# A change to a kernel

A Trainium2 kernel in Tile for eight cores. Each change is traced through the code before it is run; then its result is given, and at the end why.

## The inputs

From the reference program:

~~~python
D_MODEL = 1024
BATCH = 1
SEQ = 1024
DEPTH = 2
N_A_LAYERS = DEPTH // 2
N_B_LAYERS = DEPTH - N_A_LAYERS
MLSTM_HEADS = 8
MLSTM_QK_DIM = D_MODEL // 2 // MLSTM_HEADS
MLSTM_V_DIM = D_MODEL // MLSTM_HEADS
MLSTM_CHUNK = 64
MLSTM_SPLITS = [MLSTM_HEADS * MLSTM_QK_DIM, MLSTM_HEADS * MLSTM_QK_DIM, MLSTM_HEADS * MLSTM_V_DIM,
                MLSTM_HEADS * MLSTM_V_DIM, MLSTM_HEADS, MLSTM_HEADS]
MLSTM_IN = sum(MLSTM_SPLITS)
FOX_HEADS = 16
FOX_HEAD_DIM = D_MODEL // FOX_HEADS
FOX_BLOCK = 128
D_FF = 2816
CONV_WIDTH = 3
EPS = 1e-6
kernel_name = 'hybrid_mlstm_fox_yoco_trunk'
_drawn_inputs = setup_float32
def setup_float32(seed: int = 0) -> dict:
    key = jax.random.key(0)
    ks = jax.random.split(key, 24)
    D, H = D_MODEL, MLSTM_HEADS
    f32 = jnp.float32
    def nrm(k, shape, scale):
        return jax.random.normal(k, shape, f32) * scale
    def gain(k, shape):
        return 1.0 + 0.05 * jax.random.normal(k, shape, f32)
    x = jax.random.normal(ks[0], (BATCH, SEQ, D), f32)
    norm_mix_pre = gain(ks[1], (DEPTH, D))
    norm_mix_post = gain(ks[2], (DEPTH, D))
    norm_ffn_pre = gain(ks[3], (DEPTH, D))
    norm_ffn_post = gain(ks[4], (DEPTH, D))
    mlstm_w_in = nrm(ks[5], (N_A_LAYERS, D, MLSTM_IN), D ** -0.5)
    mlstm_b_gate = jnp.concatenate([
        nrm(ks[6], (N_A_LAYERS, H), 0.1),
        jax.random.uniform(ks[7], (N_A_LAYERS, H), f32, minval=3.0, maxval=6.0)], axis=-1)
    mlstm_norm = gain(ks[8], (N_A_LAYERS, H * MLSTM_V_DIM))
    mlstm_w_out = nrm(ks[9], (N_A_LAYERS, H * MLSTM_V_DIM, D), (H * MLSTM_V_DIM) ** -0.5)
    kv_norm = gain(ks[10], (D,))
    kv_w = nrm(ks[11], (D, 2 * D + FOX_HEADS), D ** -0.5)
    kv_b_f = jax.random.uniform(ks[12], (FOX_HEADS,), f32, minval=1.0, maxval=6.0)
    fox_w_qg = nrm(ks[13], (N_B_LAYERS, D, 2 * D), D ** -0.5)
    fox_w_out = nrm(ks[14], (N_B_LAYERS, D, D), D ** -0.5)
    ffn_w_up = nrm(ks[15], (DEPTH, D, 2 * D_FF), D ** -0.5)
    ffn_conv_w = nrm(ks[16], (DEPTH, CONV_WIDTH, 2 * D_FF), CONV_WIDTH ** -0.5)
    ffn_conv_b = nrm(ks[17], (DEPTH, 2 * D_FF), 0.02)
    ffn_w_down = nrm(ks[18], (DEPTH, D_FF, D), D_FF ** -0.5)
    return {'x': x, 'norm_mix_pre': norm_mix_pre, 'norm_mix_post': norm_mix_post,
            'norm_ffn_pre': norm_ffn_pre, 'norm_ffn_post': norm_ffn_post,
            'mlstm_w_in': mlstm_w_in, 'mlstm_b_gate': mlstm_b_gate, 'mlstm_norm': mlstm_norm,
            'mlstm_w_out': mlstm_w_out, 'kv_norm': kv_norm, 'kv_w': kv_w, 'kv_b_f': kv_b_f,
            'fox_w_qg': fox_w_qg, 'fox_w_out': fox_w_out, 'ffn_w_up': ffn_w_up,
            'ffn_conv_w': ffn_conv_w, 'ffn_conv_b': ffn_conv_b, 'ffn_w_down': ffn_w_down}
def setup_float32(seed=0):
    import zlib
    import numpy as np
    out = dict(_drawn_inputs(seed))
    spreads = {}
    factors = {}
    for name, (base, spread) in spreads.items():
        noise = np.random.default_rng([zlib.crc32(name.encode()), seed]).standard_normal(out[name].shape)
        drawn = base * np.exp(spread * noise) if base else spread * noise
        out[name] = __import__('jax').numpy.asarray(drawn.astype(out[name].dtype))
    for name, factor in factors.items():
        out[name] = (out[name] * factor).astype(out[name].dtype)
    return out
def setup_inputs():
    return {k: jnp.asarray(v).astype(jnp.bfloat16) for k, v in setup_float32(0).items()}
~~~

## The kernel

This version passes the check below. Parts that the changes do not touch are left out, as marked.

~~~python
from contextlib import ExitStack
from concourse import bass, mybir
from concourse.replica_groups import get_cc_xor_peer_info
F32 = mybir.dt.float32
BF = mybir.dt.bfloat16
ACT = mybir.ActivationFunctionType
ALU = mybir.AluOpType
AX = mybir.AxisListType
G8 = [list(range(8))]
EPS = 1e-6
D = 1024
NEG = -1.0e30
SEGS = ((0, 352), (352, 400), (752, 272))
LAST = len(SEGS) - 1
NCH = 11
def input_shard_spec():
    c8 = ("core_a", "core_b", "hbm")
    return {"x": (None, c8, None), "mlstm_norm": (None, c8)}
def kernel(tc, ins, outs):
    nc = tc.nc
    pid = nc.partition_id()
    V, A, P, T, Y = nc.vector, nc.scalar, nc.gpsimd, nc.tensor, nc.sync
    sync_dep = mybir.DependencyInfo(mybir.DependencyClass.Sync, mybir.DependencyReason.DATA)
    with ExitStack() as es:
# ... lines 25 to 29 left out
        tmp = es.enter_context(tc.sbuf_pool(name="tmp", bufs=2))
        sml = es.enter_context(tc.sbuf_pool(name="sml", bufs=2))
        es.enter_context(tc.manual_schedule())
        mmp = es.enter_context(tc.psum_pool(name="mmp", bufs=1))
        tpp = es.enter_context(tc.psum_pool(name="tpp", bufs=2))
        turn_of = {"mm": 0, "lo": 0, "hi": 0}
        def mm_tile(name, k=None):
            if k is None:
                k = turn_of["mm"]
            turn_of["mm"] = k + 1
            return mmp.tile([128, 1024], F32, name=f"{name}_{k}", offset=4096 * (k % 3))
        def bank(name, which):
            k = turn_of[which]
            turn_of[which] += 1
            return mmp.tile([128, 512], F32, name=f"{name}_{which}{k}", offset=2048 * (k % 3 + (3 if which == "hi" else 0)))
        def tp_tile(shape, dt, name):
            return tpp.tile(shape, dt, name=name, tag="tp")
        def rtile(shape, dt, name, off):
            return reg.tile(shape, dt, name=name, tag=name, offset=off)
        def r2tile(shape, dt, name, off):
            return rg2.tile(shape, dt, name=name, tag=name, offset=off)
        def after(inst, *deps):
            for d in deps:
                if d is not None:
                    tc.add_manual_dep(inst.ins, d.ins.name, sync_dep, reason="dma_gate")
            return inst
        A.preload_act_table_set("natural_log_exp_and_others")
        x_sb = cst.tile([128, D], BF, name="x_sb")
        Y.dma_start(out=x_sb[:], in_=ins["x"][0])
        nrow = cst.tile([40, 128], BF, name="nrow")
        A.dma_start(out=nrow[0:16, :], in_=ins["norm_mix_pre"].rearrange("l (k p) -> (l k) p", p=128))
        win = wts.tile([128, 8, 384], BF, name="win", tag="wqk")
        w_in = ins["mlstm_w_in"][0].rearrange("(k p) c -> p k c", p=128)
        wg = rtile([128, 8, 16], BF, "wg", 40960)
        A.dma_start(out=wg[:], in_=w_in[:, :, 3072:3088])
        bgb = cst.tile([128, 16], BF, name="bgb")
        A.dma_start(out=bgb[:], in_=ins["mlstm_b_gate"][0:1, :].partition_broadcast(128))
        Y.dma_start(out=win[:, :, 0:64], in_=w_in[:, :, bass.ds(pid * 64, 64)])
        Y.dma_start(out=win[:, :, 64:128], in_=w_in[:, :, bass.ds(pid * 64 + 512, 64)])
        Y.dma_start(out=win[:, :, 128:256], in_=w_in[:, :, bass.ds(pid * 128 + 1024, 128)])
        Y.dma_start(out=nrow[16:32, :], in_=ins["norm_ffn_pre"].rearrange("l (k p) -> (l k) p", p=128))
        Y.dma_start(out=nrow[32:40, :], in_=ins["kv_norm"].rearrange("(k p) -> k p", p=128))
        mnw = cst.tile([128, 128], BF, name="mnw")
        Y.dma_start(out=mnw[:], in_=ins["mlstm_norm"][0:1, :].partition_broadcast(128))
        wz = cst.tile([128, 256], BF, name="wz")
        V.memset(wz[:], 1.0)
        ones = cst.tile([128, 128], F32, name="ones")
        V.memset(ones[:], 1.0)
        idf = cst.tile([128, 128], F32, name="idf")
        P.affine_select(idf[:], ones[:], pattern=[[-1, 128]], compare_op=ALU.is_equal, fill=0.0, base=0, channel_multiplier=1)
        idb = cst.tile([128, 128], BF, name="idb")
        V.tensor_copy(idb[:], idf[:])
        mhalf = cst.tile([128, 8], F32, name="mhalf")
        V.memset(mhalf[:], -0.5)
        def rstd(src, name):
            r = sml.tile([128, src.shape[-1]], F32, name=name)
            P.tensor_tensor(r[:], src, mhalf[:, 0 : src.shape[-1]], ALU.pow)
            return r
        def diag(r, name, r2=None):
            d = tmp.tile([128, 128], BF, name=name, tag=name)
            if r2 is None:
                V.tensor_scalar(d[:], idb[:], r, None, ALU.mult)
            else:
                V.tensor_scalar(d[:], idb[:], r, r2, ALU.mult, ALU.mult)
            return d
        def junk():
            return tmp.tile([128, 512], BF, name="jk", tag="jk", bufs=1)
        def warm(n, src=None):
            w = mmp.tile([128, 512], F32, name="warm", offset=10240)
            m = 512 if src is None else 256
            for _ in range(n):
                T.matmul(w[:, 0:m], idb[:] if src is None else src[:, 0:128], x_sb[:, 0:512] if src is None else src[:], start=True, stop=True)
        warm(8, wz)
        def stats(proj, wb, name, xres=None):
            st = sml.tile([128, 3, 5], F32, name="st")
            V.memset(st[:, :, LAST + 1 :], 0.0)
            V.memset(st[:, 0, 4:5], EPS)
            yw = act.tile([128, D], BF, name=name + "yw", tag="yw")
            ys = {}
            def y_sq(q):
                n = SEGS[q][1]
                A.activation(junk()[:, 0:n], ys[q], ACT.Square, scale=1.0 / 32, accum_out=st[:, 0, q : q + 1])
            def y_w(q):
                sl = slice(SEGS[q][0], sum(SEGS[q]))
                V.tensor_tensor(yw[:, sl], ys[q], wb[:, sl], ALU.mult)
            def yw_sq(q):
                c, n = SEGS[q]
                if xres is not None:
                    A.activation(junk()[:, 0:n], yw[:, c : c + n], ACT.Square, scale=1.0 / 32, accum_out=st[:, 1, q : q + 1])
            def yw_x(q):
                c, n = SEGS[q]
                if xres is not None:
                    jv = tmp.tile([128, 400], BF, name="jv", tag="jv", bufs=1)
                    V.tensor_tensor_reduce(jv[:, 0:n], yw[:, c : c + n], xres[:, c : c + n], 2.0 / D, 0.0, ALU.mult, ALU.add, st[:, 2, q : q + 1])
            for q in range(LAST + 1):
                ys[q] = proj(q)
                if q < LAST:
                    y_sq(q)
                    y_w(q)
                    if q:
                        yw_sq(q - 1)
                    if q < LAST - 1:
                        yw_x(q)
            sm = sml.tile([128, 3], F32, name="sm")
            if xres is None:
                y_sq(LAST)
                V.tensor_reduce(sm[:, 0:1], st[:, 0:1, :], AX.X, ALU.add)
                y_w(LAST)
            else:
                y_w(LAST)
                yw_sq(LAST - 1)
                y_sq(LAST)
                yw_x(LAST - 1)
                yw_sq(LAST)
                yw_x(LAST)
                V.tensor_reduce(sm[:], st[:], AX.X, ALU.add)
            return yw, sm
        def turned(xb, dB, yw=None, dA=None):
            hps = [tp_tile([128, 4, 128], F32, "hps") for _ in range(2)]
            for kt in range(8):
                sl = slice(kt * 128, kt * 128 + 128)
                o = hps[kt // 4][:, kt % 4, :]
                T.matmul(o, xb[:, sl], dB[:], start=True, stop=yw is None)
                if yw is not None:
                    T.matmul(o, yw[:, sl], dA[:], start=False, stop=True)
            return hps
        def post(proj, xres, xb, s0, wb, name, hook=None):
            yw, sm = stats(proj, wb, name, xres)
            warm(14)
            r = rstd(sm[:, 0:1], "r1")
            u = sml.tile([128, 1], F32, name="u")
            V.reciprocal(u[:], sm[:, 0:1])
            V.scalar_tensor_tensor(u[:], u[:], sm[:, 1:2], s0, ALU.mult, ALU.add)
            if hook:
                hook[0]()
            s1 = sml.tile([128, 1], F32, name="s1")
            V.scalar_tensor_tensor(s1[:], sm[:, 2:3], r[:], u[:], ALU.mult, ALU.add)
            t1 = sml.tile([128, 1], F32, name="t1")
            V.tensor_scalar(t1[:], s1[:], 0.0, EPS, ALU.max, ALU.add)
            r2 = rstd(t1[:], "r2")
            if hook:
                hook[1]()
            dB = diag(r2[:], "dB")
            dA = diag(r[:], "dA", r2[:])
            if hook:
                hook[2]()
            return r, yw, s1, turned(xb, dB, yw, dA)
        def update(r, yw, xres, name):
            x1 = xres if name != "a" else act.tile([128, D], F32, name=name + "x", tag="xr")
            x1b = act.tile([128, D], BF, name=name + "xb", tag="xb")
            V.scalar_tensor_tensor(x1[:], yw[:], r[:], xres[:], ALU.mult, ALU.add)
            A.copy(x1b[:], x1[:])
            return x1, x1b
        mixA = cst.tile([128, 8, 128], BF, name="mixA")
        hal = act.tile([128, 9, 16], BF, name="hal")
        V.memset(hal[:, 0:1, :], 0.0)
        def enter_layer(*more):
            blk = ExitStack()
            halls = [rtile([128, 8, 256], BF, f"hall{p}", p * 4096) for p in range(4)]
            cc = blk.enter_context(
                tc.collective(replica_groups=G8, shared_outs=[*(h[:] for h in halls), mixA[:], hal[:, 1:9, :], *more], sems=6 + len(more))
            )
            return blk, cc, halls
        own = []
        def gather(hps, wcol, cc, halls):
            srcs = [r2tile([128, 256], BF, f"hs{p}", 512 * p) for p in range(4)]
            own.append(srcs)
            if wcol is None:
                for p in range(2):
                    A.copy(srcs[p][:], hps[0][:, 2 * p : 2 * p + 2, :])
                    V.tensor_copy(srcs[2 + p][:], hps[1][:, 2 * p : 2 * p + 2, :])
            else:
                for p in range(2):
                    for q in range(2):
                        kt = 2 * p + q
                        A.activation(
                            srcs[p][:, q * 128 : q * 128 + 128], hps[0][:, kt, :], ACT.Copy, scale=ncol[:, wcol + kt : wcol + kt + 1]
                        )
                    V.tensor_tensor(
                        srcs[2 + p][:].rearrange("p (k t) -> p k t", k=2),
                        hps[1][:, 2 * p : 2 * p + 2, :],
                        ncol[:, wcol + 4 + 2 * p : wcol + 6 + 2 * p].unsqueeze(2).broadcast_to([128, 2, 128]),
                        ALU.mult,
                    )
            def send(*ps):
                incs = [cc.remote_dma_broadcast_einops(halls[p][:], srcs[p][:], remote_sem=cc.sems[p], repeat="R p f -> S p R f") for p in ps]
                for p, n in zip(ps, incs):
                    cc.wait_inc(cc.sems[p], n, acquire=[halls[p][:]])
            return halls, send
        def hrhs(halls, kt, hf):
            o = (kt % 2) * 128
            return halls[kt // 2][:, 4 * hf : 4 * hf + 4, o : o + 128]
        def hlhs(halls, kt, r):
            o = (kt % 2) * 128
            return halls[kt // 2][:, r, o : o + 128]
        def a2a(src, cc):
            n = cc.remote_dma_broadcast_einops(mixA[:], src, remote_sem=cc.sems[4], rearrange="R p S f -> S p R f")
            cc.wait_inc(cc.sems[4], n, acquire=[mixA[:]])
        def out_proj(mixA, wo, then=None):
            def seg(q):
                c, n = SEGS[q]
                y = mmp.tile([128, 512], F32, name=f"yo{q}", offset=2048 * q)
                for r in range(8):
                    m = T.matmul(y[:, 0:n], mixA[:, r, :], wo[:, r, c : c + n], start=r == 0, stop=r == 7)
                if q == 0 and then:
                    then(m)
                return y[:, 0:n]
            return seg
        def log_sigmoid(z, n, name, out=None):
            az = sml.tile([128, n], F32, name=name + "az")
            V.scalar_tensor_tensor(az[:], z, -1.0, z, ALU.mult, ALU.min)
            e = sml.tile([128, n], F32, name=name + "e")
            A.activation(e[:], az[:], ACT.Exp)
            A.activation(e[:], e[:], ACT.Ln, bias=ones[:, 0:1])
            lf = sml.tile([128, n], F32, name=name + "lf")
            V.scalar_tensor_tensor(lf[:] if out is None else out, z, 0.0, e[:], ALU.min, ALU.subtract)
            return lf
        def cumsum(lf, nh, name):
            n = nh * 8
            cs = tp_tile([128, 2 * n], F32, name + "cs")
            T.matmul(cs[:, 0:n], utri[:], lf, start=True, stop=True)
            T.matmul(cs[:, n : 2 * n], ones[:], lf, start=True, stop=True)
            inc = sml.tile([128, nh, 9], F32, name=name + "inc")
            V.memset(inc[:, :, 0:1], 0.0)
            for h in range(nh):
                V.tensor_tensor_scan(inc[:, h, 1:9], ones[:, 0:8], cs[:, n + 8 * h : n + 8 * h + 8], 0.0, ALU.mult, ALU.add)
            F = sml.tile([128, nh, 8], F32, name=name + "F")
            V.tensor_tensor(F[:], cs[:, 0:n].rearrange("p (h b) -> p h b", b=8), inc[:, :, 0:8], ALU.add)
            return F
        def split3(src, dst, name):
            nx = sml.tile(list(src.shape), F32, name=f"{name}r")
            V.tensor_copy(dst(0), src)
            V.tensor_tensor(dst(1), src, dst(0), ALU.subtract)
            V.tensor_tensor(nx[:], src, dst(0), ALU.subtract)
            V.tensor_tensor(dst(2), nx[:], dst(1), ALU.subtract)
        def piece(i, hf):
            t0 = max(128 * i, 512 * hf)
            return t0, 512 * hf + 512 - t0
        gr = rtile([128, 8, 16], F32, "gr", 43008)
        blk, cc, halls = enter_layer(gr[:])
        j = junk()
        ss = sml.tile([128, 2], F32, name="ss")
        A.activation(j[:, 0:512], x_sb[:, 0:512], ACT.Square, scale=1.0 / 32, accum_out=ss[:, 0:1])
        jv = rtile([128, 512], BF, "jv0", 36864)
        V.tensor_tensor_reduce(jv[:], x_sb[:, 512:1024], x_sb[:, 512:1024], 1.0 / D, 0.0, ALU.mult, ALU.add, ss[:, 1:2])
        t0e = sml.tile([128, 1], F32, name="t1")
        V.tensor_scalar(t0e[:], ss[:, 0:1], ss[:, 1:2], EPS, ALU.add, ALU.add)
        r0 = rstd(t0e[:], "r2")
        s0 = cst.tile([128, 1], F32, name="s0")
        V.tensor_add(s0[:], ss[:, 0:1], ss[:, 1:2])
        tpn = tp_tile([128, 40], BF, "tpn")
        T.transpose(tpn[:, 0:16], nrow[0:16, :], idb[:16, :16])
        ncol = cst.tile([128, 40], F32, name="ncol")
        warm(3)
        dB = diag(r0[:], "dB")
        V.tensor_copy(ncol[:, 0:16], tpn[:, 0:16])
        hps = turned(x_sb, dB)
        H, send = gather(hps, 0, cc, halls)
        send(0, 1, 2)
        warm(2)
        gps = tp_tile([128, 16], F32, "gps")
        for kt in range(8):
            T.matmul(gps[:], own[0][kt // 2][:, kt % 2 * 128 : kt % 2 * 128 + 128], wg[:, kt, :], start=kt == 0, stop=kt == 7)
        warm(3)
        gs = sml.tile([128, 16], F32, name="gs")
        V.tensor_tensor(gs[:], gps[:], bgb[:], ALU.add)
        log_sigmoid(gs[:, 8:16], 8, "lm", gs[:, 8:16])
        n = cc.remote_dma_broadcast_einops(gr[:], gs[:], remote_sem=cc.sems[6], repeat="R p f -> S p R f")
        cc.wait_inc(cc.sems[6], n, acquire=[gr[:]])
        send(3)
        A.preload_act_table_set("exp_and_others")
        c6 = act.tile([128, 8, 2, 32], BF, name="c6")
        P.memset(c6[:], 0.0)
        utri = cst.tile([128, 128], F32, name="utri")
        P.affine_select(utri[:], ones[:], pattern=[[1, 128]], compare_op=ALU.is_ge, fill=0.0, base=0, channel_multiplier=-1)
        mkp = cst.tile([128, 128], F32, name="mkp")
        V.tensor_scalar(mkp[:], utri[:], NEG, -NEG, ALU.mult, ALU.add)
        mktb = cst.tile([128, 128], BF, name="mktb")
        V.tensor_scalar(mktb[:], mkp[:], -1.0, None, ALU.mult)
        mkrb = cst.tile([128, 128], BF, name="mkrb")
        zer = rtile([128, 128], F32, "zer", 36864)
        V.memset(zer[:], 0.0)
        P.affine_select(mkrb[:], zer[:], pattern=[[-1, 128]], compare_op=ALU.is_ge, fill=NEG, base=0, channel_multiplier=1)
        s8 = cst.tile([24, 8], F32, name="s8")
        V.tensor_tensor(s8[:], idf[0:24, 0:8], idf[0:24, 8:16], ALU.add)
        V.tensor_tensor(s8[:], s8[:], idf[0:24, 16:24], ALU.add)
        sel24 = cst.tile([24, 8, 128], BF, name="sel24")
        V.tensor_copy(sel24[:], s8[:].unsqueeze(2).broadcast_to([24, 8, 128]))
        mnh = cst.tile([128, 128], F32, name="mnh")
        V.tensor_scalar(mnh[:], mnw[:], 0.5, None, ALU.mult)
        vaug = r2tile([128, 8, 130], BF, "vaug", 2048)
        V.memset(vaug[:, :, 128:129], 1.0)
        kv = [mmp.tile([128, 512], F32, name=f"kv{g}", offset=(0, 2048, 8192, 10240)[g]) for g in range(4)]
        qk = [mmp.tile([128, 512], F32, name=f"qk{hf}", offset=4096 + 2048 * hf) for hf in range(2)]
        def kv_proj(r, kt, start, stop):
            lo = 0 if r < 6 else 64
            return T.matmul(
                kv[r // 2][:, r % 2 * 192 + lo : r % 2 * 192 + 192], hlhs(H, kt, r), win[:, kt, 64 + lo : 256], start=start, stop=stop
            )
        first_mm = None
        ac = act.tile([128, 8], F32, name="ac")
        abc = []
        for kt in range(8):
            for hf in range(2):
                m = T.matmul(qk[hf][:], win[:, kt, 0:128], hrhs(H, kt, hf), start=kt == 0, stop=kt == 7)
                first_mm = first_mm or m
            if kt == 6:
                for hf in range(2):
                    abc.append(tp_tile([128, 512], F32, "abc"))
                    for b in range(4):
                        T.matmul(abc[hf][:, b * 128 : b * 128 + 128], sel24[:, 4 * hf + b, :], aT[:], start=True, stop=True)
            for r in range(4):
                kv_proj(r, kt, kt == 0 and r % 2 == 0, kt == 7 and r % 2 == 1)
            if kt == 1:
                tpn = tp_tile([128, 40], BF, "tpn")
                T.transpose(tpn[:], nrow[:], idb[:40, :40])
                V.tensor_copy(ncol[:, 16:40], tpn[:, 16:40])
            elif kt == 3:
                gz = act.tile([128, 2, 8], F32, name="gz")
                for g in (1, 0):
                    V.tensor_copy(gz[:, g, :], gr[:, :, bass.ds(pid + 8 * g, 1)].rearrange("p r o -> p (r o)"))
                cs = tp_tile([128, 16], F32, "lmcs")
                T.matmul(cs[:, 8:16], ones[:], gz[:, 1, :], start=True, stop=True)
                T.matmul(cs[:, 0:8], utri[:], gz[:, 1, :], start=True, stop=True)
                inc = sml.tile([128, 9], F32, name="lminc")
                V.memset(inc[:, 0:1], 0.0)
                V.tensor_tensor_scan(inc[:, 1:9], ones[:, 0:8], cs[:, 8:16], 0.0, ALU.mult, ALU.add)
                V.tensor_sub(ac[:], gz[:, 0, :], cs[:, 0:8])
                Fs = sml.tile([128, 8], F32, name="Fs")
                V.tensor_copy(Fs[:], cs[:, 0:8])
                V.tensor_sub(ac[:], ac[:], inc[:, 0:8])
                a3 = sml.tile([128, 24], BF, name="a3")
                split3(ac[:], lambda k: a3[:, 8 * k : 8 * k + 8], "sa")
            elif kt == 5:
                atp = tp_tile([24, 128], BF, "atp")
                T.transpose(atp[:], a3[:], idb[:])
                aT = sml.tile([24, 128], BF, name="aT")
                V.tensor_copy(aT[:], atp[:])
        after(Y.dma_start(out=win[:, :, 256:384], in_=w_in[:, :, bass.ds(pid * 128 + 2048, 128)]), first_mm)
        wo = [wts.tile([128, 8, D], BF, name="wo0", tag="wo")]
        def load_wo(t, src, *dep):
            sv = src.rearrange("(r p) d -> p r d", p=128)
            for q in range(4):
                after(Y.dma_start(out=t[:, 2 * q : 2 * q + 2, :], in_=sv[:, 2 * q : 2 * q + 2, :]), *dep)
        def load_up(l, c, *dep):
            w = wts.tile([128, 8, 512], BF, name=f"wup{l}_{c}", tag=f"wup{c}")
            for gv in range(2):
                load_up_half(l, c, gv, w, dep[gv * (len(dep) - 1)] if dep else None)
            return w
        def load_up_half(l, c, gv, w, dep, k0=0, k1=8):
            if w is None:
                w = wts.tile([128, 8, 512], BF, name=f"wup{l}_{c}", tag=f"wup{c}")
            src = ins["ffn_w_up"][l].rearrange("(k p) c -> p k c", p=128)
            c0 = gv * 2816 + c * 256
            after(Y.dma_start(out=w[:, k0:k1, gv * 256 : gv * 256 + 256], in_=src[:, k0:k1, c0 : c0 + 256]), dep)
            return w
        def load_down(l, c, *dep):
            w = rtile([128, 2, D], BF, f"wdn{l}_{c}", c * 4096)
            src = ins["ffn_w_down"][l].rearrange("(f p) d -> p f d", p=128)
            after(Y.dma_start(out=w[:], in_=src[:, 2 * c : 2 * c + 2, :]), *dep)
            return w
        wpost = []
        def load_wpost(nm, l, *dep):
            t = cst.tile([128, D], BF, name=f"{nm}{l}", tag="wpost", bufs=2)
            after(Y.dma_start(out=t[:], in_=ins[nm][l : l + 1, :].partition_broadcast(128)), *dep)
            wpost.append(t)
# ... lines 396 to 402 left out
        cwr = act.tile([44, 2, 4, 128], BF, name="cwr", tag="xb")
# ... lines 404 to 406 left out
        bfx = cst.tile([128, 16], BF, name="bfx")
# ... lines 408 to 410 left out
        ops = []
        def o_proj(rs):
            for r in rs:
                if r in (0, 4, 6):
                    ops.append(mmp.tile([128, 512], F32, name=f"ops{r}", offset=2048 if r == 4 else 0))
                o = r * 128 if r < 4 else r % 2 * 128
                for kt in range(8):
                    T.matmul(ops[-1][:, o : o + 128], hlhs(H, kt, r), win[:, kt, 256:384], start=kt == 0, stop=kt == 7)
# ... lines 419 to 421 left out
        def run_max(hf):
            sl = slice(hf * 512, hf * 512 + 512)
            V.tensor_tensor_scan(
                Mb[:, sl], ones[:, 0:1].broadcast_to([128, 512]), abc[hf][:], 0.0 if hf == 0 else Mb[:, 511:512], ALU.mult, ALU.max
            )
        def v_out(g, copy):
            copy(vaug[:, 2 * g : 2 * g + 2, 0:128], kv[g][:, 0:384].rearrange("p (r c) -> p r c", c=192)[:, :, 64:192])
        th = act.tile([128, D], BF, name="th", tag="xr")
        hsT = r2tile([128, 8, 128], BF, "hsT", 0)
        enm = act.tile([128, 8], F32, name="enm")
# ... lines 432 to 436 left out
        e1 = sml.tile([128, 12], F32, name="e1")
        SO = (0, 0, 2, 6)
        def k_out(hf):
            A.copy(kT[:, 512 * hf : 512 * hf + 512], qk[hf][64:128, :])
        def q_out(hf):
            A.activation(qT[:, 512 * hf : 512 * hf + 512], qk[hf][0:64, :], ACT.Copy, scale=0.125)
        def exps(c):
            for k in range(2):
                i = 2 * c + k
                o, w = 256 * k, 256 - 128 * k
                A.activation(pt[c][:, o : o + w], Mb[:, 128 * i : 128 * i + w], ACT.Exp, bias=ac[:, i : i + 1], scale=-1.0)
                dd = pt[c][:, o : o + 128]
                P.affine_select(dd, dd, pattern=[[1, 128]], compare_op=ALU.is_ge, fill=0.0, base=0, channel_multiplier=-1)
        def scores(c):
            ps = tp_tile([128, 384], F32, "stp")
            for k in range(2):
                i = 2 * c + k
                o, w = 256 * k, 256 - 128 * k
                T.matmul(ps[:, o : o + w], kT[:, 128 * i : 128 * i + 128], qT[:, 128 * i : 128 * i + w], start=True, stop=True)
            return lambda: V.tensor_tensor(pt[c][:], ps[:], pt[c][:], ALU.mult)
        def e1_diff():
            for c in range(1, 4):
                V.tensor_scalar(e1[:, SO[c] : SO[c] + 2 * c], ac[:, 0 : 2 * c], Mb[:, 256 * c - 1 : 256 * c], None, ALU.subtract)
        def e2_exp(c):
            A.activation(e2[:, 256 * c - 256 : 256 * c], Mb[0:64, 256 * c : 256 * c + 256], ACT.Exp, bias=Mb[0:64, 256 * c - 1 : 256 * c], scale=-1.0)
        def k_scaled(g):
            kk = kv[g][:, 0:384].rearrange("p (r c) -> p r c", c=192)[:, :, 0:64]
            for c in range(g + 1, 4):
                o = SO[c] + 2 * g
                V.tensor_tensor(kp[:, o : o + 2, :], kk, e1[:, o : o + 2].unsqueeze(2).broadcast_to([128, 2, 64]), ALU.mult)
        def q_scaled(hf):
            lo = 256 if hf == 0 else 512
            V.scalar_tensor_tensor(
                qs[:, lo : 512 * hf + 512], qk[hf][0:64, lo - 512 * hf : 512], 0.125, e2[:, lo - 256 : 512 * hf + 256], ALU.mult, ALU.mult
            )
        def state(sp, c):
            for i in range(2 * c):
                T.matmul(
                    sp[0:64, 129 * (c - 1) : 129 * c], kp[:, SO[c] + i, :], vaug[:, i, 0:129], start=i == 0, stop=i == 2 * c - 1
                )
        def num(c):
            nps = mmp.tile([128, 2, 256], F32, name=f"np{c}", offset=(6144, 8192, 10240, 4096)[c])
            for jj in range(2):
                jb = 2 * c + jj
                terms = [(pt[c][:, 128 * jj : 128 * jj + 128], vaug[:, 2 * c, 0:129])]
                if jj:
                    terms.append((pt[c][:, 256:384], vaug[:, jb, 0:129]))
                if c:
                    terms.append((qs[:, 128 * jb : 128 * jb + 128], Sb[:, 129 * (c - 1) : 129 * c]))
                for n, (l_, r_) in enumerate(terms):
                    T.matmul(nps[:, jj, 0:129], l_, r_, start=n == 0, stop=n == len(terms) - 1)
            return nps
        def o_tanh(c):
            sl = slice(256 * c, 256 * c + 256)
            src = ops[max(0, c - 1)]
            o = 256 if c == 1 else 0
            A.activation(th[:, sl], src[:, o : o + 256], ACT.Tanh, scale=0.5)
            return th[:, sl].rearrange("p (r c) -> p r c", c=128)
        def o_gate(c):
            V.scalar_tensor_tensor(
                sgw[:, 2 * c : 2 * c + 2, :], o_tanh(c), 1.0, mnh[:].unsqueeze(1).broadcast_to([128, 2, 128]), ALU.add, ALU.mult
            )
        def head_norm(c, nps):
            ss2 = sml.tile([128, 2], F32, name="ss2")
            den = sml.tile([128, 2], F32, name="den")
            A.activation(den[:], nps[:, :, 128], ACT.Abs)
            for jj in range(2):
                j = junk()
                A.activation(j[:, 0:128], nps[:, jj, 0:128], ACT.Square, accum_out=ss2[:, jj : jj + 1])
            V.tensor_tensor(den[:], den[:], enm[:, 2 * c : 2 * c + 2], ALU.max)
            V.scalar_tensor_tensor(den[:], den[:], EPS, den[:], ALU.mult, ALU.mult)
            V.scalar_tensor_tensor(den[:], ss2[:], 1.0 / 128, den[:], ALU.mult, ALU.add)
            return rstd(den[:], f"r4{c}")
        hs = [tmp.tile([128, 4, 128], BF, name="hs", tag="ho") for _ in range(2)]
        def head_turn(c):
            h = hs[c // 2][:, 2 * (c % 2) : 2 * (c % 2) + 2, :]
            def rest(copy):
                tpt = tp_tile([128, 256], BF, "hst")
                for jj in range(2):
                    T.transpose(tpt[:, jj * 128 : jj * 128 + 128], h[:, jj, :], idb[:])
                return copy(hsT[:, 2 * c : 2 * c + 2, :], tpt[:].rearrange("p (j c) -> p j c", c=128))
            return h, rest
        def head_out(c, nps, ff):
            h, rest = head_turn(c)
            for jj in range(2):
                V.scalar_tensor_tensor(h[:, jj, :], nps[:, jj, 0:128], ff[:, jj : jj + 1], sgw[:, 2 * c + jj, :], ALU.mult, ALU.mult)
            return rest
        def head_late(c, nps, ff):
            h, rest = head_turn(c)
            hx = rtile([128, 2, 128], F32, f"hx{c}", 36864 + 1024 * (c - 2))
            for jj in range(2):
                A.activation(hx[:, jj, :], nps[:, jj, 0:128], ACT.Copy, scale=ff[:, jj : jj + 1])
            V.tensor_tensor(h, hx[:], sgw[:, 2 * c : 2 * c + 2, :], ALU.mult)
            return rest
        md = rtile([128, 8, 128], F32, "md", 36864)
        def m_diag(hf):
            sl = slice(4 * hf, 4 * hf + 4)
            P.tensor_tensor(
                md[:, sl, :],
                Mb[:, 512 * hf : 512 * hf + 512].rearrange("p (j c) -> p j c", c=128),
                idf[:].unsqueeze(1).broadcast_to([128, 4, 128]),
                ALU.mult,
            )
# ... lines 540 to 545 left out
        def kv_all(r):
            for kt in range(8):
                kv_proj(r, kt, kt == 0, kt == 7)
# ... lines 549 to 580 left out
        sp = mmp.tile([128, 512], F32, name="sp", offset=4096)
# ... lines 582 to 585 left out
        mt = sml.tile([128, 8], F32, name="mt")
        V.tensor_reduce(mt[:], md[:], AX.X, ALU.add)
        V.tensor_tensor(mt[:], mt[:], inc[:, 0:8], ALU.add)
        V.tensor_tensor(mt[:], mt[:], Fs[:], ALU.add)
        A.activation(enm[:], mt[:], ACT.Exp, scale=-1.0)
        n0 = num(0)
# ... lines 592 to 620 left out
        for k in range(2):
            t = cst.tile([128, D], BF, name=f"wpost0{k}", tag="wpost", bufs=2)
            for h in range(2):
                p = 64 * k + 32 * h
                ps = mmp.tile([128, 512], F32, name=f"wps{k}{h}", offset=((8192, 2048), (4096, 6144))[k][h])
                T.matmul(ps[:], wz[p : p + 1, 0:128], wrow[p : p + 1, :], start=True, stop=True)
                (A.copy if k else V.tensor_copy)(t[:, 512 * h : 512 * h + 512], ps[:])
            wpost.append(t)
        warm(4)
        cw = []
        for l in range(2):
            c = cst.tile([128, 4, 44], F32, name=f"cw{l}")
# ... lines 633 to 637 left out
        def ffn(hps, l, wcol, name, mid, upd, cc, blk, enter):
            hb = act.tile([128, 8, 2], BF, name=name + "hb", tag="hb")
            for g in range(2):
                gate_dma = V.tensor_tensor(
                    hb[:, 4 * g : 4 * g + 4, :],
                    hps[g][:, :, 126:128],
                    ncol[:, wcol + 4 * g : wcol + 4 * g + 4].unsqueeze(2).broadcast_to([128, 4, 2]),
                    ALU.mult,
# ... lines 646 to 652 left out
            V.tensor_tensor(
                hT[:, 4:8, 2:130], hps[1][:], ncol[:, wcol + 4 : wcol + 8].unsqueeze(2).broadcast_to([128, 4, 128]), ALU.mult
            )
            for kt in range(4):
                A.activation(hT[:, kt, 2:130], hps[0][:, kt, :], ACT.Copy, scale=ncol[:, wcol + kt : wcol + kt + 1])
            warm(4)
            halo = V.tensor_copy(hT[:, :, 0:2], hal[:, bass.ds(pid, 1), :].rearrange("p o (k t) -> p (o k) t", t=2))
# ... lines 660 to 662 left out
            def gate(c, ys):
                gl = tmp.tile([128, 2, 128], F32, name="gl", tag="gl")
                A.activation(gl[:], ys[0][:], ACT.Gelu_apprx_tanh)
                (V if c == NCH - 1 else P).tensor_tensor(gall[:, 2 * c : 2 * c + 2, :], gl[:], ys[1][:], ALU.mult)
            prev = None
            for c in range(NCH):
                u = mm_tile("up", c + 1)
                w = wup[l][c]
                for gv in range(2):
                    for q in range(2):
                        o = gv * 512 + q * 256
                        if c + gv + q == 0:
                            for t0, t1 in ((2, 130), (0, 2)):
                                for kt in range(8):
                                    T.matmul(u[:, o + t0 : o + t1], w[:, kt, 0:128], hT[:, kt, t0:t1], start=kt == 0, stop=kt == 7)
                            continue
                        for kt in range(8):
# ... lines 680 to 682 left out
                ys = [tmp.tile([128, 2, 128], F32, name=f"cy{gv}", tag=f"cy{gv}") for gv in range(2)]
                for gv in range(2):
                    y = ys[gv]
                    us = tmp.tile([128, 2, 130], F32, name=f"us{gv}", tag=f"us{gv}")
                    A.copy(us[:], u[:, gv * 512 : gv * 512 + 512].rearrange("p (q c) -> p q c", c=256)[:, :, 0:130])
                    for q in range(2):
                        ft = gv * 22 + 2 * c + q
                        w0, w1, w2, wb = (cw[l][:, j, ft : ft + 1] for j in range(4))
                        if gv == 0:
                            A.activation(y[:, q, :], us[:, q, 2:130], ACT.Identity, bias=wb, scale=w2)
                        else:
                            (V if c == NCH - 1 else P).tensor_scalar(y[:, q, :], us[:, q, 2:130], w2, wb, ALU.mult, ALU.add)
                    for q in range(2):
                        ft = gv * 22 + 2 * c + q
                        w0, w1, w2, wb = (cw[l][:, j, ft : ft + 1] for j in range(4))
                        V.scalar_tensor_tensor(y[:, q, :], us[:, q, 1:129], w1, y[:, q, :], ALU.mult, ALU.add)
                    for q in range(2):
                        ft = gv * 22 + 2 * c + q
                        w0, w1, w2, wb = (cw[l][:, j, ft : ft + 1] for j in range(4))
                        V.scalar_tensor_tensor(y[:, q, :], us[:, q, 0:128], w0, y[:, q, :], ALU.mult, ALU.add)
                if prev:
                    gate(*prev)
# ... lines 705 to 707 left out
            y2 = [mmp.tile([128, 512], F32, name=f"ydn{q}", offset=2048 * q) for q in range(LAST + 1)]
            def dn(f, q):
                c, n = SEGS[q]
                T.matmul(y2[q][:, 0:n], gall[:, f, :], wdn[l][f // 2][:, f % 2, c : c + n], start=f == 0, stop=f == 21)
# ... lines 712 to 716 left out
            def seg(q):
                for f in range(nf, 22):
                    dn(f, q)
                return y2[q][:, 0 : SEGS[q][1]]
# ... lines 721 to 723 left out
        def mid0(halo):
# ... lines 725 to 727 left out
            wkq = wts.tile([128, 8, 528], BF, name="wkq", tag="wqk")
# ... lines 729 to 736 left out
        def mid1(halo):
            load_wpost("norm_ffn_post", 1, halo)
            wup[1] += [load_up(1, 10, halo)]
            wdn.append([load_down(1, c, halo) for c in range(NCH)])
        def enter_last():
            blk = ExitStack()
            fins = [rtile([128, 7, 256], BF, f"fin{p}", 4096 * p) for p in range(4)]
            cc = blk.enter_context(tc.collective(replica_groups=G8, shared_outs=[f[:] for f in fins], sems=4))
            return blk, cc, fins
        r, yw, s1, hps = post(out_proj(mixA, wo[0]), x_sb, x_sb, s0[:], wpost[0], "a")
        gr2 = []
        def enter_fox():
            gr2.append(rtile([128, 8, 16], F32, "gr2", 31744))
            return enter_layer(gr2[0][:])
        y1, (x1, x1b), (blk, cc, halls) = ffn(hps, 0, 16, "f0", mid0, lambda: update(r, yw, x_sb, "a"), cc, blk, enter_fox)
        (wkq,) = wkq_
        kTh = [rtile([99, D], BF, f"kTh{h}", 16384 + 2048 * h) for h in range(2)]
# ... lines 754 to 758 left out
        def fold(eng, c0, c1, w0, kts=range(8)):
            for kt in kts:
                eng.tensor_scalar(wkq[:, kt, c0:c1], wkq[:, kt, c0:c1], ncol[:, w0 + kt : w0 + kt + 1], None, ALU.mult)
        def fold_kq(kts):
            for kt in kts:
                fold(V, 0, 128, 32, (kt,))
                fold(V, 128, 256, 8, (kt,))
        def fold_f():
            V.tensor_tensor(wkq[:, :, 512:528], wkq[:, :, 512:528], ncol[:, 32:40].unsqueeze(2).broadcast_to([128, 8, 16]), ALU.mult)
        r, yw, s2, hps = post(y1, x1, x1b, s1[:], wpost[1], "b", (fold_f, lambda: fold_kq(range(2)), lambda: fold_kq(range(2, 5))))
        H, send = gather(hps, None, cc, halls)
        send(0, 1)
        gps = tp_tile([128, 16], F32, "gps")
        for kt in range(8):
            T.matmul(gps[:], own[1][kt // 2][:, kt % 2 * 128 : kt % 2 * 128 + 128], wkq[:, kt, 512:528], start=kt == 0, stop=kt == 7)
        warm(5)
        gs = sml.tile([128, 16], F32, name="gs")
        V.tensor_tensor(gs[:], gps[:], bfx[:], ALU.add)
        log_sigmoid(gs[:], 16, "lx", gs[:])
        A.preload_act_table_set("exp_and_others")
# ... lines 779 to 783 left out
        cc.wait_inc(cc.sems[6], n, acquire=[gr2[0][:]])
# ... lines 785 to 794 left out
        kps = [mmp.tile([128, 512], F32, name=f"fkps{g}", offset=8192 + 2048 * g) for g in range(2)]
        q1 = mmp.tile([128, 512], F32, name="fq1", offset=6144)
        def q_proj(ps, hf, kt):
            T.matmul(ps[:], wkq[:, kt, 128:256], hrhs(H, kt, hf), start=kt == 0, stop=kt == 7)
        first_mm = None
        for kt in range(8):
            for hf in range(2):
                m = T.matmul(kps[hf][:], wkq[:, kt, 0:128], hrhs(H, kt, hf), start=kt == 0, stop=kt == 7)
                first_mm = first_mm or m
            q_proj(q1, 1, kt)
            if kt == 2:
                lf2 = act.tile([128, 2, 8], F32, name="fz")
# ... lines 807 to 809 left out
                nC = sml.tile([128, 2, 8], F32, name="nC")
                V.tensor_scalar(nC[:], Cc[:], -1.0, None, ALU.mult)
                split3(nC[:], lambda k: c6v[:, :, :, k], "sc")
                x2, x2b = update(r, yw, x1, "b")
            elif kt == 5:
                ctp = tp_tile([35, 1024], BF, "ctp")
# ... lines 816 to 820 left out
        wo.append(wts.tile([128, 8, D], BF, name="wo1", tag="wo"))
# ... lines 822 to 833 left out
        def vg_proj(r_, k):
            if r_ % 2 == 0 and k == 0:
                vg[0] = tp_tile([128, 512], F32, "vg")
            ps = vg[0]
            for kt in range(4 * k, 4 * k + 4):
                T.matmul(ps[:, r_ % 2 * 256 : r_ % 2 * 256 + 256], hlhs(H, kt, r_), wkq[:, kt, 256:512], start=kt == 0, stop=kt == 7)
            if r_ % 2 and k:
                pw = ps[:].rearrange("p (r c) -> p r c", c=256)
                A.copy(va2[:, r_ - 1 : r_ + 1, :, 0:64], pw[:, :, 0:128].rearrange("p r (h c) -> p r h c", c=64))
                th = junk()
                tv = th[:, 0:256].rearrange("p (r c) -> p r c", c=128)
                A.activation(tv, pw[:, :, 128:256], ACT.Tanh, scale=0.5)
                P.tensor_scalar(sg[:, r_ - 1 : r_ + 1, :], tv, 1.0, None, ALU.add)
        def pass1(h, hf):
            mx = sml.tile([128, 4, 2], F32, name="mx")
            nmb = sml.tile([128, 4], BF, name="nmb")
            def block(jj, c0):
                w = min(512, 128 * (4 * hf + jj) + 128 - c0)
                last = c0 == 512 * hf
                ps = bank("s1", "lo")
                T.matmul(ps[:, 0:w], qTh[h][hf][:, 128 * jj : 128 * jj + 128], kTh[h][:, c0 : c0 + w], start=True, stop=True)
                m = mx[:, jj, c0 // 512 : c0 // 512 + 1]
                if last:
                    jm = rtile([128, 512], BF, "jm", 41984)
                    V.tensor_tensor_reduce(jm[:, 0:w], ps[:, 0:w], mkw[:, 512 - w : 512], 1.0, -3.0e38, ALU.add, ALU.max, m)
                else:
                    V.tensor_reduce(m, ps[:, 0:w], AX.X, ALU.max)
            def neg():
                if hf:
                    V.tensor_tensor(mx[:, :, 0], mx[:, :, 0], mx[:, :, 1], ALU.max)
                V.tensor_scalar(nmb[:], mx[:, :, 0], -1.0, None, ALU.mult)
            def rows():
                mr = tp_tile([128, 512], F32, "mr")
                for jj in range(4):
                    T.matmul(mr[64:65, jj * 128 : jj * 128 + 128], nmb[:, jj : jj + 1], idb[:], start=True, stop=True)
                A.copy(qTh[h][hf][64:65, :], mr[64:65, :])
            blocks = [lambda jj=jj, c0=c0: block(jj, c0) for jj in range(4) for c0 in ((0, 512) if hf else (0,))]
            return blocks, neg, rows
        og = [tmp.tile([128, 4, 128], BF, name=f"og{hf}", tag="ho") for hf in range(2)]
        ogT = r2tile([128, 8, 128], BF, "ogT", 0)
        where2 = {}
        def pt_tile(h, hf, gi):
            if hf == 0:
                off = ((31744, 39936, 43008), (44032, None, 24576))[h][gi]
                if off is None:
                    return r2tile([128, 384], BF, "pg", 6208)
            else:
                off = 24576 + 1024 * (8 * h + gi)
            return rtile([128, 512], BF, f"pf{h}{hf}{gi}", off)
        def pass2(h, hf):
            def group(gi, ids):
# ... lines 885 to 888 left out
                for i in ids:
                    t0, w = piece(i, hf)
                    dg = 128 * i >= 512 * hf
                    T.matmul(
                        ps[:, o : o + w],
                        kTh[h][:, 128 * i : 128 * i + 128],
                        qTh[h][hf][:, t0 - 512 * hf : t0 - 512 * hf + w],
                        start=True,
                        stop=hf + h == 0 or hf == 1 or not dg,
                    )
                    if dg and hf == 0 and h:
                        T.matmul(ps[:, o : o + 128], idb[:], mktb[:], start=False, stop=True)
                    elif dg:
                        dgs.append(o)
# ... lines 903 to 905 left out
                for d in dgs:
                    P.affine_select(
                        pt[:, d : d + 128], pt[:, d : d + 128], pattern=[[1, 128]], compare_op=ALU.is_ge, fill=0.0, base=0, channel_multiplier=-1
                    )
            ids = ((0,), (1,), (2, 3)) if hf == 0 else ((0,), (1,), (2,), (3,), (4,), (5,), (6, 7))
            return [lambda gi=gi, x=x: group(gi, x) for gi, x in enumerate(ids)]
        def pv(h, hf, late=False):
# ... lines 913 to 919 left out
            rs = sml.tile([128, 4], F32, name="rs")
            V.reciprocal(rs[:], op[:, :, 64])
            if late:
                ox = rtile([128, 4, 64], F32, "ox", 41984)
                for jj in range(4):
                    A.activation(ox[:, jj, :], op[:, jj, 0:64], ACT.Copy, scale=rs[:, jj : jj + 1])
                sl = slice(h * 64, h * 64 + 64)
                P.tensor_tensor(og[hf][:, :, sl], ox[:], sg[:, 4 * hf : 4 * hf + 4, sl], ALU.mult)
                return
            for jj in range(4):
# ... lines 930 to 932 left out
        def turn(hf, copy):
            tpt = tp_tile([128, 512], BF, "ogt")
            for jj in range(4):
                T.transpose(tpt[:, jj * 128 : jj * 128 + 128], og[hf][:, jj, :], idb[:])
            return copy(ogT[:, 4 * hf : 4 * hf + 4, :], tpt[:].rearrange("p (j c) -> p j c", c=128))
# ... lines 938 to 940 left out
        def run(*steps):
            for x in steps:
                x()
        q0 = tp_tile([128, 512], F32, "fq0")
        def q0_part(k):
            for kt in range(2 * k, 2 * k + 2):
                q_proj(q0, 0, kt)
        def q0_out():
            A.activation(qTh[0][0][0:64, :], q0[0:64, :], ACT.Copy, scale=0.125)
            A.activation(qTh[1][0][0:64, :], q0[64:128, :], ACT.Copy, scale=0.125)
# ... lines 951 to 958 left out
        run(*b10[1:3])
        pv(0, 0, True)
        pv(1, 0)
        turn(1, A.copy)
# ... lines 963 to 966 left out
        warm(6)
        r, yw, s3, hps = post(out_proj(mixA, wo[1]), x2, x2b, s2[:], wpost[2], "c")
        y3, (x3, _), (blk, cc, fins) = ffn(hps, 1, 24, "f1", mid1, lambda: update(r, yw, x2, "c"), cc, blk, enter_last)
        yw, sm = stats(y3, wpost[3], "l")
        r = rstd(sm[:, 0:1], "r1")
        outv = outs[0][0].rearrange("(r p) f -> p r f", p=128)
        mine = act.tile([128, D], BF, name="mine", tag="xb")
        for p in range(4):
            sl = slice(p * 256, p * 256 + 256)
            V.scalar_tensor_tensor(mine[:, sl], yw[:, sl], r[:], x3[:, sl], ALU.mult, ALU.add)
        for arm in tc.SwitchCoreId([mybir.EngineType.Pool]):
            me = arm.logical % 8
            routes = [get_cc_xor_peer_info(arm.logical - me + k, k, node_id_4=arm.node_id_4) for k in range(8)]
            if not me:
                cc.wait_entry_barrier(synchronizes=[f[:] for f in fins])
            for p in range(4):
                if me:
# ... lines 984 to 990 left out
                    )
                else:
                    cc.wait_inc(cc.sems[p], sum(x.peer_dma_mask.bit_count() for x in routes[1:]), acquire=[fins[p][:]])
        blk.close()
# ... lines 995 to 999 left out
~~~

## The check

Each version is built for the chip and then run in the instruction-level simulator with its race detector on. The run must end, and the outputs must be finite and agree with the reference within bounds. A version can fail by a data race, a semaphore race, a deadlock, NaN or inf, wrong values, a read of memory that it has not written, or a refusal by the build. The simulator fills memory that was never written with NaN and refuses most reads of bytes that still belong to an earlier tile. Tile gives a tile its slot at its first write; tiles of one tag take their slots in the order in which the code first writes them, while other ready work may be reordered; a deadlock over slots is found when the kernel is built. The race detector takes semaphore waits and drains, with what follows from them, as order. Queue order serves between TensorE's matmuls and transposes, except in the row-tile case below; on another engine it does not order a compute instruction's write after an earlier compute instruction's read, whatever the distance. It also counts as data races, when nothing orders them, two engines on one PSUM bank and 32-partition quadrant, reads included; two matmuls from different row tiles of one tiling mode into one bank and quadrant; and two Pool instructions in which different Q7 cores both read or both write the same 16 partitions, the cores being counted from each operand's start partition. A wait on an engine's compute instruction covers its earlier compute instructions. Most reads of SBUF or PSUM bytes last written under another tensor's name are refused, padding included.

## Change 1, to the kernel above

~~~diff
--- before.py
+++ after.py
@@ -146,12 +146,15 @@
             return yw, sm
         def turned(xb, dB, yw=None, dA=None):
             hps = [tp_tile([128, 4, 128], F32, "hps") for _ in range(2)]
-            for kt in range(8):
-                sl = slice(kt * 128, kt * 128 + 128)
-                o = hps[kt // 4][:, kt % 4, :]
-                T.matmul(o, xb[:, sl], dB[:], start=True, stop=yw is None)
-                if yw is not None:
-                    T.matmul(o, yw[:, sl], dA[:], start=False, stop=True)
+            for src, d in ((xb, dB),) if yw is None else ((xb, dB), (yw, dA)):
+                for kt in range(8):
+                    T.matmul(
+                        hps[kt // 4][:, kt % 4, :],
+                        src[:, kt * 128 : kt * 128 + 128],
+                        d[:],
+                        start=src is xb and kt % 4 == 0,
+                        stop=kt % 4 == 3 and (yw is None or src is yw),
+                    )
             return hps
         def post(proj, xres, xb, s0, wb, name, hook=None):
             yw, sm = stats(proj, wb, name, xres)
@@ -164,9 +167,8 @@
                 hook[0]()
             s1 = sml.tile([128, 1], F32, name="s1")
             V.scalar_tensor_tensor(s1[:], sm[:, 2:3], r[:], u[:], ALU.mult, ALU.add)
-            t1 = sml.tile([128, 1], F32, name="t1")
-            V.tensor_scalar(t1[:], s1[:], 0.0, EPS, ALU.max, ALU.add)
-            r2 = rstd(t1[:], "r2")
+            r2 = sml.tile([128, 1], F32, name="r2")
+            P.tensor_scalar(r2[:], s1[:], EPS, -0.5, ALU.max, ALU.pow)
             if hook:
                 hook[1]()
             dB = diag(r2[:], "dB")
@@ -272,11 +274,9 @@
         A.activation(j[:, 0:512], x_sb[:, 0:512], ACT.Square, scale=1.0 / 32, accum_out=ss[:, 0:1])
         jv = rtile([128, 512], BF, "jv0", 36864)
         V.tensor_tensor_reduce(jv[:], x_sb[:, 512:1024], x_sb[:, 512:1024], 1.0 / D, 0.0, ALU.mult, ALU.add, ss[:, 1:2])
-        t0e = sml.tile([128, 1], F32, name="t1")
-        V.tensor_scalar(t0e[:], ss[:, 0:1], ss[:, 1:2], EPS, ALU.add, ALU.add)
-        r0 = rstd(t0e[:], "r2")
         s0 = cst.tile([128, 1], F32, name="s0")
-        V.tensor_add(s0[:], ss[:, 0:1], ss[:, 1:2])
+        V.tensor_scalar(s0[:], ss[:, 0:1], ss[:, 1:2], EPS, ALU.add, ALU.add)
+        r0 = rstd(s0[:], "r2")
         tpn = tp_tile([128, 40], BF, "tpn")
         T.transpose(tpn[:, 0:16], nrow[0:16, :], idb[:16, :16])
         ncol = cst.tile([128, 40], F32, name="ncol")
~~~

### Trace

1. The diff in order.
 - Hunk A, `turned`: the loop over kt with two matmuls each becomes a loop over sources, `(xb, dB)` and then `(yw, dA)`, with eight kt inside. `start` is set only at kt 0 and 4 of the first source, `stop` only at kt 3 and 7 of the last. It touches the two "tp" slots of `tpp`.
 - Hunk B, `post`: `t1` and its `rstd` go. One Pool `tensor_scalar` computes max(s1, EPS) to the power -0.5 into an `sml` tile r2 of shape [128, 1].
 - Hunk C, entry: `t0e` goes. `s0` now holds ss0 + ss1 + EPS, and `r0` is taken from it.

2. Hunk A, geometry. `tp_tile([128, 4, 128], F32, "hps")` is 4 × 128 × 4 = 2048 bytes per partition, one whole bank. `hps[0]` takes kt 0 to 3 and `hps[1]` takes kt 4 to 7. Each output has M = 128 (the columns of `src[:, kt * 128 : kt * 128 + 128]`), so all four quadrants are written.

3. Does a matmul with start False at kt 1 add onto stale or NaN data? First trip: kt 0 has start True. The Trainium skill's PSUM page says that first_mm clears the written bits of the whole 2 KiB bank over the quadrants written, and that a later matmul without it overwrites where the bit is clear. So kt 0 fills columns 0–127 and sets those bits. At kt 1, columns 128–255 have clear bits and are overwritten; kt 2 and 3 do the same. At kt 4, start is True in the other bank, and kt 5 to 7 follow it. No stale byte enters.

4. The second source. For kt 0 to 7, `src is xb` is False, so start is False everywhere. Every column's bit was set in the first pass, so each matmul adds. Column block 2 holds xb·dB from the first pass and then gains yw·dA, the same two terms in the same order as before. Could a start in between clear them? The only starts are kt 0 and kt 4 of the first pass, both before any yw matmul. `warm` writes `mmp` at offset 10240, another pool and another bank. PE completes matmuls in program order, so nothing intrudes.

5. The `is` tests. In the entry call yw is None, the tuple has one pair, and stop is set at kt 3 and 7. In `post` the pairs are x_sb, x1b or x2b against a separate "yw" tile, so `src is yw` is True only on the second pass. Stop then falls on the last write into each bank. Blocks 0 to 2 never get their own stop; the same PSUM page says that last_mm behaves as flag 0, so the values do not depend on it.

6. Readers and slots. `gather` reads `hps[0]` on ScalarE and `hps[1]` on VectorE, each after all of `turned` in program order. Tile orders a reader behind the last write to its bank, so ScalarE meets no write in progress. First writes remain `hps[0]` and then `hps[1]`. At entry, `tpn` is copied by `V.tensor_copy(ncol[:, 0:16], tpn[:, 0:16])`, coded before `turned`, so the slot needed by `hps[1]` is freed by work that does not depend on these matmuls. No slot cycle arises. In `post`, the first eight matmuls need only dB, and `dA` is written by VectorE before the call, so no new wait points backwards.

7. Hunk B, legality. `P.tensor_scalar(r2[:], s1[:], EPS, -0.5, ALU.max, ALU.pow)` has SBUF fp32 input and output and immediate scalars, with no PSUM operand. Pool already runs a two-immediate-slot `tensor_scalar` in `vg_proj` and `ALU.pow` in `rstd`; the Trainium skill does not list the ALU ops of Pool's tensor_scalar, but both are arithmetic ops and neither needs an integer dtype. s1 is fully written by VectorE in the line before, a cross-engine dependency that Tile tracks.

8. Pool neighbours. `rstd(sm[:, 0:1], "r1")` writes another tile, and both instructions span partitions 0–127 from partition 0, so each Q7 core keeps its own 16 partitions. The result r2 is read by VectorE in `diag(r2[:], "dB")` and as the second pointer scalar beside `r[:]`, both fp32. The r2 tile keeps name and shape, so the rotation r0, a, b, c over two slots stands; the removed t1 has no other printed reader.

9. Hunk B, value. Formerly the root's argument was max(s1, 0) + EPS; now it is max(s1, EPS). Does EPS go missing? That depends on s0. Hunk C puts EPS into s0, and `V.scalar_tensor_tensor(u[:], u[:], sm[:, 1:2], s0, ALU.mult, ALU.add)` adds s0 into u, and u into s1. So post "a" has the mean square plus EPS once. Post "b" is given `s1[:]`, which carries that EPS, and post "c" is given `s2[:]`. EPS is counted exactly once in each. The max keeps the base positive, so pow yields no NaN.

10. Hunk C. `V.tensor_scalar(s0[:], ss[:, 0:1], ss[:, 1:2], EPS, ALU.add, ALU.add)` has the operands of the removed t0e line. ss column 0 comes from ScalarE and column 1 from VectorE, both written earlier. `r0 = rstd(s0[:], "r2")` takes a [128, 1] source, so `mhalf[:, 0:1]` fits. s0 lives in `cst` and is not rewritten in any printed line, so Pool's read and post "a"'s read both see it. `sml` only shrinks.

11. Left-out lines (parts of `ffn` and the stretches between) do not show a use of t1 or s0; nothing printed rests on them.

12. Weighing. No fault was found. The riskiest new access is the kt 1–3 and 5–7 matmul without start, closed by `start=src is xb and kt % 4 == 0` clearing the bank first, one bank per hps tile. Next is the moved EPS, closed by s0 flowing through u into every s1. A small remainder is the Pool max/pow pair. The forecast is that it passes.

Verdict before the run: it passes the check (chance of passing: 91 in 100).

### Result

The version was refused by the build.

~~~text
AssertionError: tensor_scalar on nc.gpsimd: op0=max and op1=pow must each be one of bypass, add, subtract, mult, max, min, is_equal, is_gt, is_ge, is_le, is_lt, the Pool engine's TENSOR_SCALAR op set (neuron-cc: NCC_IXCG966 "Instruction engine check failed (Pool)"; a bit-vector op pair is a Vector-engine-only form there, NCC_IBIR766). not_equal and the bit-vector ops run on nc.vector.tensor_scalar; divide, pow, mod and abs_max on neither engine's tensor_scalar
~~~

## Trying a fix

The build refuses a `tensor_scalar` on nc.gpsimd with op0=max and op1=pow: `pow` is outside the Pool op set the message lists, and the message says that pow runs on neither engine's `tensor_scalar`. The only printed line with that pair is `P.tensor_scalar(r2[:], s1[:], EPS, -0.5, ALU.max, ALU.pow)` in `post`, which change 1 added. Step 7 of the trace took `ALU.pow` in `rstd` as support, but `rstd` calls `P.tensor_tensor`, another instruction. A repair has to split the pair: the max as a one-operation `tensor_scalar`, and the power through `rstd` with `mhalf`. Moving the line to VectorE would be refused too. The max goes on VectorE, where `s1` is written, in the former `t1` tile, so max(s1, EPS) to the power -0.5 is kept. No other printed `tensor_scalar` uses pow.

~~~diff
--- before.py
+++ after.py
@@ -168,6 +168,7 @@
             s1 = sml.tile([128, 1], F32, name="s1")
             V.scalar_tensor_tensor(s1[:], sm[:, 2:3], r[:], u[:], ALU.mult, ALU.add)
-            r2 = sml.tile([128, 1], F32, name="r2")
-            P.tensor_scalar(r2[:], s1[:], EPS, -0.5, ALU.max, ALU.pow)
+            t1 = sml.tile([128, 1], F32, name="t1")
+            V.tensor_scalar(t1[:], s1[:], EPS, None, ALU.max)
+            r2 = rstd(t1[:], "r2")
             if hook:
                 hook[1]()
~~~

The pair max and pow is gone; `rstd` already builds with its `tensor_tensor` pow, and the passing version wrote `t1` on VectorE in the same place. The tile `t1` returns with its old shape, so space is no greater than before, and r2 keeps its tag. What remains is what the refusal hid: the regrouped starts in `turned`, sound by the bank-wide clearing of the written bits, and EPS carried in `s0`. Both look right, so a pass is likely. Chance of passing: 92 in 100.

The patched version passed the check.

The run confirms that the build accepts the split and that the regrouped `turned` and the EPS moved into `s0` pass together with it; no run tested either alone, and the patched version was not run on a chip. The patch cures the fault. It gives up the fused Pool instruction, so max and pow are two instructions again. The max could also have stayed on Pool, whose listed set holds it.

## Why change 1 failed

Each op of a `tensor_scalar` must come from the set of the engine that runs it, and the build asserts this. The rule and the exact set come from the message. Before the change, `rstd` kept the power in `P.tensor_tensor(r[:], src, mhalf[:, 0 : src.shape[-1]], ALU.pow)`, with the exponent held in a tile, which this check of `tensor_scalar` does not cover.

On a chip. The build refuses this version, so no program exists and nothing reaches a chip.

The trace in hindsight. Step 7 went wrong. It closed the question of legality because "both are arithmetic ops and neither needs an integer dtype", which does not decide whether an op is in the instruction's set. It joined two separate facts: Pool runs a `tensor_scalar` in `vg_proj`, and Pool runs `ALU.pow` in `rstd`. No printed line of the kernel before the change has the two together, and its printed Pool `tensor_scalar` lines use only `ALU.add` or `ALU.mult`. That kernel keeps a whole tile, `mhalf`, filled with -0.5, whose only printed use is as the tensor operand of `pow`; this hinted at the restriction without proving it.

Step 7 also calls the `vg_proj` line a "two-immediate-slot" use, but its second slot is `None`. Step 12 ranked the Pool pair as a small remainder. The risk it put first, the matmuls without `start`, was still in the patched version, which passed.

To carry over. When a change puts an op into a `tensor_scalar`, alone or fused with another, check each op against that instruction's own op set on its engine: `pow` working in Pool's `tensor_tensor` does not carry over, and `pow` is refused in `tensor_scalar` on Pool and Vector alike.
